# A change to a kernel

A Trainium2 kernel in raw Bass. Each change is traced through the code before it is run; then its result is given, and at the end why.

## The inputs

From the reference program:

~~~python
D_MODEL = 1024
BATCH = 1
SEQ = 256
DEPTH = 2
GRID_W = 64
CTX_LEN = 256
A_HEAD_DIM = 64
A_HEADS = D_MODEL // (2 * A_HEAD_DIM)
A_KV_HEADS = A_HEADS // 4
WINDOW = 128
A_BLOCK = WINDOW
ROPE_BASE = 10000.0
ROPE_AXIS = A_HEAD_DIM // 2
B_DV = 64
B_DK = B_DV // 2
B_HEADS = D_MODEL // (4 * B_DV)
GLA_RANK = 16
GLA_TAU = 16.0
GLA_CHUNK = 16
C_DH = 64
C_HEADS = D_MODEL // (4 * C_DH)
MLSTM_CHUNK = 64
MLSTM_CONV = 3
A_OUT = A_HEADS * A_HEAD_DIM
A_KV = A_KV_HEADS * A_HEAD_DIM
B_KW = B_HEADS * B_DK
B_VW = B_HEADS * B_DV
C_W = C_HEADS * C_DH
MIX_WIDTH = A_OUT + B_VW + C_W
IN_SPLITS = (A_OUT, A_KV, A_KV, B_KW, B_KW, B_VW, B_VW, GLA_RANK, GLA_RANK, C_W, C_W, C_W, 4 * C_HEADS, C_W)
IN_WIDTH = A_OUT + 2 * A_KV + 2 * B_KW + 2 * B_VW + 2 * GLA_RANK + 4 * C_W + 4 * C_HEADS
D_FF = 2816
FFN_RES = 0.5
N_MOD = 9
EPS = 1e-6
kernel_name = 'hybrid_headgroup_diffusion_block'
_drawn_inputs = setup_inputs
def setup_inputs(seed: int = 0) -> dict:
    key = jax.random.key(seed)
    ks = jax.random.split(key, 24)
    def nrm(k, shape, s):
        return jax.random.normal(k, shape, jnp.float32) * s
    n_l = DEPTH
    return {
        'x': nrm(ks[0], (BATCH, SEQ, D_MODEL), 1.0),
        'c': nrm(ks[1], (BATCH, D_MODEL), 1.0),
        'ctx': nrm(ks[2], (BATCH, CTX_LEN, D_MODEL), 1.0),
        'c_ctx': nrm(ks[3], (D_MODEL,), 1.0),
        'ada_w': nrm(ks[4], (n_l, D_MODEL, N_MOD * D_MODEL), D_MODEL ** -0.5),
        'ada_b': nrm(ks[5], (n_l, N_MOD * D_MODEL), 0.02),
        'norm_g': 1.0 + nrm(ks[6], (n_l, 6, D_MODEL), 0.02),
        'ffn1_wg': nrm(ks[7], (n_l, D_MODEL, D_FF), D_MODEL ** -0.5),
        'ffn1_wu': nrm(ks[8], (n_l, D_MODEL, D_FF), D_MODEL ** -0.5),
        'ffn1_wd': nrm(ks[9], (n_l, D_FF, D_MODEL), D_FF ** -0.5),
        'ffn2_wg': nrm(ks[10], (n_l, D_MODEL, D_FF), D_MODEL ** -0.5),
        'ffn2_wu': nrm(ks[11], (n_l, D_MODEL, D_FF), D_MODEL ** -0.5),
        'ffn2_wd': nrm(ks[12], (n_l, D_FF, D_MODEL), D_FF ** -0.5),
        'w_in': nrm(ks[13], (n_l, D_MODEL, IN_WIDTH), D_MODEL ** -0.5),
        'b_in': nrm(ks[14], (n_l, IN_WIDTH), 0.02),
        'w_out': nrm(ks[15], (n_l, MIX_WIDTH, D_MODEL), MIX_WIDTH ** -0.5),
        'attn_sink': nrm(ks[16], (n_l, A_HEADS), 0.5),
        'gla_w_alpha': nrm(ks[17], (n_l, 2, GLA_RANK, B_KW), GLA_RANK ** -0.5),
        'gla_b_alpha': nrm(ks[18], (n_l, 2, B_KW), 0.1),
        'gla_norm': 1.0 + nrm(ks[19], (n_l, B_VW), 0.02),
        'mlstm_conv': nrm(ks[20], (n_l, MLSTM_CONV, 2 * C_W), MLSTM_CONV ** -0.5),
        'mlstm_f_bias': jnp.linspace(3.0, 6.0, C_HEADS, dtype=jnp.float32) + nrm(ks[21], (n_l, 2, C_HEADS), 0.1),
        'mlstm_norm': 1.0 + nrm(ks[22], (n_l, C_W), 0.02),
    }
def setup_inputs(seed=0):
    import zlib
    import numpy as np
    out = dict(_drawn_inputs(seed))
    spreads = {}
    factors = {}
    for name, (base, spread) in spreads.items():
        noise = np.random.default_rng([zlib.crc32(name.encode()), seed]).standard_normal(out[name].shape)
        drawn = base * np.exp(spread * noise) if base else spread * noise
        out[name] = jnp.asarray(drawn.astype(out[name].dtype))
    for name, factor in factors.items():
        out[name] = (out[name] * factor).astype(out[name].dtype)
    return out
~~~

## The kernel

This version passes the check below. Parts that the changes do not touch are left out, as marked.

~~~python
import math
from contextlib import ExitStack
import concourse.bass as bass
from concourse import mybir
ALU = mybir.AluOpType
ACT = mybir.ActivationFunctionType
F32 = mybir.dt.float32
F32R = mybir.dt.float32r
U32 = mybir.dt.uint32
AX_X = mybir.AxisListType.X
P = 128
DM = 1024
KT = DM // P
LAT = 256
CTX = 256
TOK = LAT + CTX
TT = TOK // P
DEPTH = 2
D_FF = 2816
# ... lines 20 to 27 stand in the diff
C_HEADS, C_DIM = 4, 64
RANK, TAU = 16, 16.0
FFN_RES = 0.5
# ... lines 31 to 38 left out
T_Q, T_GQ, T_GG, T_OG, T_MQ, T_MV, T_K, T_V, T_GK, T_GV, T_SMALL = 0, 4, 5, 7, 9, 13, 15, 16, 17, 18, 20
# ... lines 40 to 45 left out
V_GLAN = V_CONV + 12
V_MLN = V_GLAN + 2
V_BA = V_MLN + 2
N_VEC2 = V_BA + 2
# ... lines 50 to 52 left out
for _j, _col in enumerate(TILE_COLS):
    if BIAS_RUNS and BIAS_RUNS[-1][1] + P * BIAS_RUNS[-1][2] == _col:
# ... lines 55 to 60 stand in the diff
        for q in range(2):
            units += [(f"gu{q}", layer, 2 * KT * P)] * FT
            units += [(f"dn{q}", layer, FT // 2 * P)] * (2 * KT)
# ... lines 64 to 68 left out
def hybrid_block_kernel(nc, x, c, ctx_in, c_ctx, ada_w, ada_b, norm_g, ffn1_wg, ffn1_wu, ffn1_wd, ffn2_wg, ffn2_wu,
# ... lines 70 to 72 left out
    with ExitStack() as stack:
# ... lines 74 to 78 left out
        def own(name, shape, dt=F32):
            offset = cursor[0]
            cursor[0] += sized(shape, dt)
            return place(name, shape, dt, offset)
        def overlay(start, size, tensors):
            made, offset = [], start
            for name, shape, dt in tensors:
                made.append(place(name, shape, dt, offset))
                offset += sized(shape, dt)
            assert offset <= start + size, (tensors[0][0], offset - start, size)
            return made
        ROWB = KT * TOK * 4
        H = own("H", [P, KT, TOK])
        U_AT, U_SIZE = cursor[0], 2 * ROWB
        cursor[0] += U_SIZE
        HT_AT, HT_SIZE = cursor[0], 2 * FT * TOK * 4
        cursor[0] += HT_SIZE
        raw = [own(f"raw{s}", [P, 2 * KT * P]) for s in range(2)]
# ... lines 97 to 103 stand in the diff
        rstd = own("rstd", [P, TOK])
# ... lines 105 to 125 stand in the diff
             ("vm_tok", [P, TT, C_HEADS, C_DIM + 1], F32), ("y_tok", [P, TT, DM], F32), ("rot", [P, P], F32),
# ... lines 127 to 146 left out
        (g_f, g_i, g_b, g_max, wc0, wc1, xg0, xg1, a_col, em_col, c_den) = overlay(U_AT, U_SIZE, [
# ... lines 148 to 150 left out
        w_c, xg = [wc0, wc1], [xg0, xg1]
# ... lines 152 to 158 stand in the diff
        hi_ready = [sem(f"hi_ready{s}") for s in range(2)]
        lo_ready = [sem(f"lo_ready{s}") for s in range(2)]
# ... lines 161 to 172 stand in the diff
        POST = ("y_ready", "ysq_ready", "ysq_added", "ss_done", "ss_rms", "ss_rstd", "y_scaled", "h_added")
        MIX = ("proj_ready", "v_turned", "v_ready", "vm_ready", "rot_done", "rope_step", "swap_done",
# ... lines 175 to 182 left out
        post = {n: sem(n) for n in POST}
        mixer = {n: sem(n) for n in MIX}
        def wait(eng, semaphore, value):
            if not (isinstance(value, int) and value <= 0):
                eng.wait_ge(semaphore, value)
        def steps(eng, count, body):
            for i in range(count):
                body(i)
        def split_hi(act, n, i=0, per=1):
            if n >= len(units):
                return
            s, k, size = n % 2, n // 2 + per * i, units[n][2]
            act.wait_ge(raw_loaded[s], 32 * k + 32)
            wait(act, unit_used[s], k)
            nc.scalar.activation(w_hi[s][:, 0:size], raw[s][:, 0:size], ACT.Copy).then_inc(hi_ready[s], 1)
        def split_lo(dve, n, i=0, per=1):
            if n >= len(units):
                return
            s, k, size = n % 2, n // 2 + per * i, units[n][2]
            dve.wait_ge(hi_ready[s], k + 1)
            nc.vector.tensor_tensor(w_lo[s][:, 0:size], raw[s][:, 0:size], w_hi[s][:, 0:size].bitcast(F32),
                                    ALU.subtract).then_inc(lo_ready[s], 1)
# ... lines 205 to 209 left out
        def unit_done(eng, n0, i, per, j):
            eng.wait_ge(unit_used[(n0 + j) % 2], (n0 + j) // 2 + i * (per // 2) + 1)
        def products(acc, wh, wl, xh, xl, first, last):
            nc.tensor.matmul(acc, wh, xh, start=first, stop=False)
            nc.tensor.matmul(acc, wh, xl, start=False, stop=False)
# ... lines 215 to 230 stand in the diff
            first_unit.setdefault((kind, layer), n)
        def width(layer, part):
            return LAT if layer == DEPTH - 1 and part > 0 else TOK
        block = stack.enter_context(nc.Block())
        @block.sync
        def _(sp):
            sp.dma_start(rows_c[0:KT, :], c.rearrange("a (k p) -> (a k) p", p=P)).then_inc(c_loaded, 16)
            sp.dma_start(rows_c[KT:2 * KT, :], c_ctx.rearrange("(k p) -> k p", p=P)).then_inc(c_loaded, 16)
# ... lines 239 to 247 stand in the diff
                def body(i):
                    for j in range(2):
                        s, k = (n0 + j) % 2, (n0 + j) // 2 + i
                        wait(sp, lo_ready[s], k)
                        for w in range(2):
                            sp.dma_start(raw[s][:, w * DM:(w + 1) * DM].rearrange("p (k c) -> p k c", k=KT),
                                         src[w][:, :, bass.ds(i * (2 * P) + j * P, P)]).then_inc(raw_loaded[s], 16)
                steps(sp, FT // 2, body)
            def down(layer, q):
                n0 = first_unit[f"dn{q}", layer]
                src = ffn_w[q][2][layer].rearrange("(k p) d -> p k d", p=P)
                half = FT // 2
                def body(i):
                    for j in range(2):
                        s, k = (n0 + j) % 2, (n0 + j) // 2 + i
                        wait(sp, lo_ready[s], k)
                        dst = raw[s][:, 0:half * P].rearrange("p (k c) -> p k c", k=half)
                        for k0, k1 in ((0, 6), (6, half)):
                            sp.dma_start(dst[:, k0:k1, :], src[:, j * half + k0:j * half + k1, bass.ds(i * P, P)])\
                                .then_inc(raw_loaded[s], 16)
# ... lines 268 to 274 left out
            for layer in range(DEPTH):
                gate_up(layer, 0)
                down(layer, 0)
                src = w_in[layer].rearrange("(k p) f -> p k f", p=P)
# ... lines 279 to 281 left out
                src = w_out[layer].rearrange("(k p) f -> p k f", p=P)
# ... lines 283 to 285 left out
                down(layer, 1)
            for t in range(LAT // P):
                sp.wait_ge(out_copied, 2 * t + 2)
                sp.dma_start(out[0, t * P:(t + 1) * P, :], Y_ffn[:, 2 * t:2 * t + 2, :].rearrange("p a b -> p (a b)"))\
                    .then_inc(out_stored, 16)
# ... lines 291 to 307 stand in the diff
                    nc.gpsimd.memset(rows_v[2 * la + 1][:], 0.0).then_inc(rows_cleared, 1)
                pool.wait_ge(rows_cleared, 2 * DEPTH)
                for la in range(DEPTH):
                    v1, v2, b = rows_v[2 * la], rows_v[2 * la + 1], b_in[la]
                    parts = [(v1[0:MOD_TILES, :], ada_b[la].rearrange("(j p) -> j p", p=P)),
# ... lines 313 to 340 left out
            def gla(layer):
# ... lines 342 to 355 left out
                for lev in range(len(LEVELS)):
# ... lines 357 to 359 left out
                    wait(pool, m["gla_mm"], B_HEADS * (lev - 1))
                    nc.gpsimd.tensor_tensor(gla_kq[lev % 2][:, 0, 0:T], proj[:, T_GK, 0:T], gla_x[lev % 2][:, 0, 0:T],
                                            ALU.mult).then_inc(m["gla_k"], 1)
# ... lines 363 to 396 stand in the diff
                    else:
                        act.wait_ge(post["h_added"], KT * (z - 1) + k + 1)
# ... lines 399 to 404 stand in the diff
                        part = tmp_b[k % 2][:, st * LAT:(st + 1) * LAT]
                        ins = nc.scalar.activation(part, part, ACT.Identity, bias=mod[layer][:, 3 * q, k, st:st + 1],
                                                   scale=mod[layer][:, 3 * q + 1, k, st:st + 1])
                    ins.then_inc(norm["moded"], 1)
                    act.wait_ge(norm["moded"], KT * z + k + 1)
                    nc.scalar.activation(u_hi[:, k, 0:T], tmp_b[k % 2][:, 0:T], ACT.Copy).then_inc(norm["uhi_ready"], 1)
# ... lines 411 to 416 stand in the diff
                        unit_done(act, n0, i, 2, j)
                        wait(act, gated["prod_ready"], FT * g + f - 1)
                        nc.scalar.activation(tmp_a[j][:, 0:T], bank[2 * j][:, 0:T], ACT.Silu).then_inc(gated["silu_ready"], 1)
# ... lines 420 to 425 stand in the diff
                nc.scalar.activation(tmp_a[b][:, 0:T], bank[4 + b][:, 0:T], ACT.Square).then_inc(post["ysq_ready"], 1)
            def down(layer, q, z, T):
                n0 = first_unit[f"dn{q}", layer]
                def body(i):
                    for t in range(2):
                        for j in range(2):
                            ahead = 2 * t + j + 1
                            ahead_of(split_hi, act, n0, i, 4, ahead)
                        unit_done(act, n0, i, 4, 2 * t + 1)
                        post_tile(Y_ffn, z, 2 * i + t, t, T)
# ... lines 436 to 557 left out
            def turn_y(layer, m, T):
                for f in range(KT):
                    if f < 4:
                        act.wait_ge(m["yt_turned"], f + 1)
                        src = bank[f][:, 0:T]
                    else:
                        act.wait_ge(m["yt_full"], f - 3)
                        src = tmp_b[f % 2][:, 0:T]
                    nc.scalar.activation(u_hi[:, f, 0:T], src, ACT.Copy).then_inc(m["yt_hi"], 1)
            def project_out(layer, z, T):
                n0 = first_unit["out", layer]
                for t in range(KT):
                    if t % 2 == 0:
                        split_hi(act, n0 + t // 2 + 1)
                    unit_done(act, n0, 0, 2, t // 2)
                    post_tile(Y_mix, z, t, t % 2, T)
                mean_root(T, post["ss_done"], post["ss_rms"], z + 1)
# ... lines 575 to 589 stand in the diff
                gate_up(layer, 0, 2 * layer, TOK)
                down(layer, 0, z, TOK)
                norm_in(layer, 1, z + 1, TOK)
# ... lines 593 to 602 left out
            for t in range(LAT // P):
                for g in range(2):
                    act.wait_ge(out_turned, 2 * t + g + 1)
                    nc.scalar.activation(Y_ffn[:, 2 * t + g, :], bank[2 * t + g][:], ACT.Copy).then_inc(out_copied, 1)
        @block.vector
        def _(dve):
            def invert(need, need_count, ready, ready_count, T):
                dve.wait_ge(need, need_count)
# ... lines 611 to 617 stand in the diff
                                            ALU.subtract).then_inc(norm["u_ready"], 1)
                for k in range(KT):
                    wait(dve, norm["u_ready"], KT * z + k - 1)
                    nc.vector.tensor_tensor(tmp_b[k % 2][:, 0:T], H[:, k, 0:T], rstd[:, 0:T], ALU.mult)\
                        .then_inc(norm["scaled"], 1)
# ... lines 623 to 628 stand in the diff
                    for j in range(2):
                        f = 2 * i + j
                        ahead_of(split_lo, dve, n0, i, 2, j + 1)
                        dve.wait_ge(gated["silu_ready"], FT * g + f + 1)
                        wait(dve, gated["ht_ready"], FT * g + f - 1)
                        nc.vector.tensor_tensor(tmp_b[j][:, 0:T], bank[2 * j + 1][:, 0:T], tmp_a[j][:, 0:T],
                                                ALU.mult).then_inc(gated["prod_ready"], 1)
# ... lines 636 to 641 stand in the diff
                if first:
                    ins = nc.vector.tensor_copy(sq_sum[:, 0:T], tmp_a[b][:, 0:T])
                else:
                    dve.wait_ge(post["ysq_added"], KT * z + t)
                    ins = nc.vector.tensor_tensor(sq_sum[:, 0:T], sq_sum[:, 0:T], tmp_a[b][:, 0:T], ALU.add)
# ... lines 647 to 652 stand in the diff
                        .then_inc(post["y_scaled"], 1)
                scale(0)
                for k in range(KT):
                    if k + 1 < KT:
                        scale(k + 1)
                    dve.wait_ge(post["y_scaled"], KT * z + k + 1)
                    for st in range(T // LAT):
                        cols = slice(st * LAT, (st + 1) * LAT)
                        ins = nc.vector.scalar_tensor_tensor(H[:, k, cols], tmp_b[k % 2][:, cols],
                                                             mod[layer][:, 3 * q + 2, k, st:st + 1], H[:, k, cols],
                                                             ALU.mult, ALU.add)
                    ins.then_inc(post["h_added"], 1)
            def down(layer, q, z, T):
                n0 = first_unit[f"dn{q}", layer]
                def body(i):
                    for t in range(2):
                        for j in range(2):
# ... lines 670 to 701 stand in the diff
                    nc.vector.tensor_copy(vm_tok[:, 2 * g:2 * g + 2, :, 0:C_DIM],
# ... lines 703 to 913 left out
                    def step(ins):
                        nonlocal n
                        n += 1
                        ins.then_inc(m["hid_step"], 1)
                        dve.wait_ge(m["hid_step"], n)
# ... lines 919 to 953 left out
            def turn_y(layer, m, T):
# ... lines 955 to 959 left out
                for f in range(4, KT):
# ... lines 961 to 963 left out
                    gain = V_GLAN + f - 4
# ... lines 965 to 973 left out
            def project_out(layer, z, T):
                n0 = first_unit["out", layer]
                for t in range(KT):
# ... lines 977 to 1002 stand in the diff
                T = width(layer, 1)
                attention(layer, m, T // P)
                gla(layer, m, T)
# ... lines 1006 to 1014 left out
        def _(pe):
            def begin(n, i=0, per=1):
# ... lines 1017 to 1059 stand in the diff
                    for j in range(2):
# ... lines 1061 to 1066 stand in the diff
                        for w, k in turns:
                            if first and w == 0:
                                pe.wait_ge(norm["u_ready"], KT * z + k + 1)
# ... lines 1070 to 1086 stand in the diff
                half = FT // 2
                def body(i):
                    for t in range(2):
                        wait(pe, post["ysq_ready"], KT * z + 2 * i + t - 1)
                        for j in range(2):
                            s = begin(n0 + 2 * t + j, i, 2)
                            for k in range(half):
                                f = j * half + k
# ... lines 1095 to 1103 stand in the diff
                n0 = first_unit["in", layer]
# ... lines 1105 to 1110 stand in the diff
                        for k in range(KT):
# ... lines 1112 to 1175 left out
                def values(i):
                    qb, h = i // A_HEADS, i % A_HEADS
                    first_tile = 0 if qb < 2 else 2
                    n = TT - first_tile
                    g = h // (A_HEADS // A_GROUPS)
                    pe.wait_ge(m["pt_ready"], i + 1)
                    wait(pe, m["o_ready"], i - 1)
                    for cc in range(n):
                        last = nc.tensor.matmul(bank[6 + i % 2][:, 0:A_DIM], probs_t[i % 2][:, cc, :],
                                                v_tok[:, first_tile + cc, g * A_DIM:(g + 1) * A_DIM], start=(cc == 0), stop=(cc == n - 1))
                    last.then_inc(m["pv_done"], 1)
# ... lines 1187 to 1296 left out
            nc.tensor.transpose(bank[0][:, 0:2 * KT], rows_c[:], ident[0:2 * KT, 0:2 * KT]).then_inc(c_turned, 1)
            pe.wait_ge(x_loaded, 32)
            pe.wait_ge(c_ready, 1)
            for k in range(KT):
                wait(pe, x_copied, k - 3)
# ... lines 1302 to 1320 stand in the diff
                project(layer, m, z + 1)
                T = width(layer, 1)
                attention(layer, m, T // P)
                gla(layer, m, T)
# ... lines 1325 to 1342 left out
    ident = np.eye(P, dtype=np.float32)
# ... lines 1344 to 1380 left out
        args.append(nc.dram_tensor(name, a.shape, _mybir.dt.from_np(a.dtype), kind="ExternalInput").ap())
# ... lines 1382 to 1388 left out
~~~

## The check

Each version is built for the chip and then run in the instruction-level simulator with its race detector on. The run must end, and the outputs must be finite and agree with the reference within bounds. A version can fail by a data race, a semaphore race, a deadlock, NaN or inf, wrong values, a read of memory that it has not written, or a refusal by the build. The simulator fills memory that was never written with NaN and refuses most reads of bytes that still belong to an earlier tile. The race detector takes semaphore waits and drains, with what follows from them, as order. Queue order serves between TensorE's matmuls and transposes, except in the row-tile case below; on another engine it does not order a compute instruction's write after an earlier compute instruction's read, whatever the distance. It also counts as data races, when nothing orders them, two engines on one PSUM bank and 32-partition quadrant, reads included; two matmuls from different row tiles of one tiling mode into one bank and quadrant; and two Pool instructions in which different Q7 cores both read or both write the same 16 partitions, the cores being counted from each operand's start partition. A wait on an engine's compute instruction covers its earlier compute instructions. Most reads of SBUF or PSUM bytes last written under another tensor's name are refused, padding included.

## Change 1, to the kernel above

~~~diff
--- before.py
+++ after.py
@@ -20,8 +20,12 @@
 FT = D_FF // P
 N_MOD = 9
 MOD_TILES = N_MOD * KT
-FIRST_GROUPS = 5
-FIRST_TILES = 4 * FIRST_GROUPS
+BLOCK = 4 * P
+QUARTERS = 4
+ADA_ORDER = ([(0, b) for b in (0, 2, 1, 3)] + [(0, b) for b in range(4, 2 * N_MOD)] + [(1, b) for b in range(2 * N_MOD)])
+FIRST_BLOCKS = 4
+BESIDE = {(0, 0): (4, 15), (0, 1): (19, 30)}
+TURN = {0: (15, 17), 1: (17, 19), 2: (30, 32), 3: (32, 34), 4: (34, 36)}
 EPS = 1e-6
 A_HEADS, A_DIM, A_GROUPS = 8, 64, 2
 B_HEADS, B_DK, B_DV = 4, 32, 64
@@ -55,6 +59,11 @@
         BIAS_RUNS[-1][2] += 1
     else:
         BIAS_RUNS.append([_j, _col, 1])
+def blocks_before(layer, mods):
+    return 1 + max(o for o, (la, b) in enumerate(ADA_ORDER) if la == layer and b // 2 in mods)
+MODS_BEFORE = [blocks_before(z // 3, (3 * (z % 3), 3 * (z % 3) + 1)) for z in range(3 * DEPTH)]
+MODS_BEFORE_POST = [blocks_before(z // 3, (3 * (z % 3) + 2,)) for z in range(3 * DEPTH)]
+COLUMNS_FREE = [FIRST_BLOCKS] + [TURN[z - 1][1] for z in range(1, 3 * DEPTH)]
 def weight_units():
     units = []
     for layer in range(DEPTH):
@@ -97,7 +106,9 @@
         w_hi = [own(f"w_hi{s}", [P, 2 * KT * P], F32R) for s in range(2)]
         w_lo = [own(f"w_lo{s}", [P, 2 * KT * P], F32R) for s in range(2)]
         ADA_AT = cursor[0]
-        ada_slot = [own(f"ada_slot{s}", [P, KT, P]) for s in range(2)]
+        ada_slot = [own(f"ada_slot{s}", [P, KT // QUARTERS, BLOCK]) for s in range(2)]
+        ada_row = own("ada_row", [P, BLOCK])
+        pick = own("pick", [P, 2])
         tmp_a = [own(f"tmp_a{i}", [P, TOK]) for i in range(2)]
         tmp_b = [own(f"tmp_b{i}", [P, TOK]) for i in range(2)]
         sq_sum = tmp_b[0]
@@ -105,21 +116,20 @@
         ident = own("ident", [P, P])
         ones = own("ones", [P, P])
         mod = [own(f"mod{la}", [P, N_MOD, KT, 2]) for la in range(DEPTH)]
-        vec1 = [own(f"vec1_{la}", [P, MOD_TILES + 6 * KT]) for la in range(DEPTH)]
+        vec1 = [own(f"vec1_{la}", [P, 2, MOD_TILES]) for la in range(DEPTH)]
         vec2 = [own(f"vec2_{la}", [P, N_VEC2]) for la in range(DEPTH)]
-        silu_c = own("silu_c", [P, 2 * KT])
+        silu_c = own("silu_c", [P, 2 * KT + 30])
         eps_col = own("eps_col", [P, 1])
         assert cursor[0] <= nc.sbuf_top, (cursor[0], nc.sbuf_top)
         u_hi, u_lo = overlay(U_AT, U_SIZE, [("u_hi", [P, KT, TOK], F32R), ("u_lo", [P, KT, TOK], F32R)])
         ht_hi, ht_lo = overlay(HT_AT, HT_SIZE, [("ht_hi", [P, FT, TOK], F32R), ("ht_lo", [P, FT, TOK], F32R)])
         (Y_ffn,) = overlay(U_AT, U_SIZE, [("Y_ffn", [P, KT, TOK], F32)])
         (Y_mix,) = overlay(HT_AT, HT_SIZE, [("Y_mix", [P, KT, TOK], F32)])
-        (first_u,) = overlay(U_AT, U_SIZE, [("ada_first_u", [P, KT, 4 * P], F32)])
         (rows_x, rows_c, *rest) = overlay(HT_AT, HT_SIZE, [
             ("rows_x", [P, TT, DM], F32), ("rows_c", [2 * KT, P], F32),
             *((f"rows_v{i}", [P, P], F32) for i in range(2 * DEPTH)),
-            *((f"ada_first{g}", [P, KT, 4 * P], F32) for g in range(FIRST_GROUPS - 1))])
-        rows_v, ada_first = rest[:2 * DEPTH], rest[2 * DEPTH:] + [first_u]
+            *((f"ada_first{g}", [P, KT, BLOCK], F32) for g in range(FIRST_BLOCKS))])
+        rows_v, ada_first = rest[:2 * DEPTH], rest[2 * DEPTH:]
         (proj, v_tok, vm_tok, y_tok, rot, swap, cos, sin, band, level_mask, w_alpha, sink, gate_sel, f_bias,
          gla_cross) = overlay(HT_AT, HT_SIZE, [
              ("proj", [P, N_PROJ, TOK], F32), ("v_tok", [P, TT, 3 * P], F32),
@@ -152,7 +162,7 @@
         ln_c, ln_sq, ln_s = overlay(U_AT, U_SIZE, [
             ("ln_c", [P, TT * 4, 64], F32), ("ln_sq", [P, TT * 4, 64], F32), ("ln_s", [P, 4, TT * 4], F32)])
         bank = [stack.enter_context(nc.psum_tensor(f"bank{i}", [P, 512], F32)) for i in range(8)]
-        mod_acc = bank[6][:, 0:2 * MOD_TILES]
+        ada_acc = bank[6]
         def sem(name):
             return stack.enter_context(nc.semaphore(name))
         raw_loaded = [sem(f"raw_loaded{s}") for s in range(2)]
@@ -161,12 +171,13 @@
         unit_used = [sem(f"unit_used{s}") for s in range(2)]
         ada_loaded = [sem(f"ada_loaded{s}") for s in range(2)]
         ada_used = [sem(f"ada_used{s}") for s in range(2)]
-        first_loaded = [sem(f"first_loaded{g}") for g in range(FIRST_GROUPS)]
-        first_used = sem("first_used")
+        first_loaded = [sem(f"first_loaded{g}") for g in range(FIRST_BLOCKS)]
+        ada_summed, ada_rows, ada_turned, mod_part, mod_done, pick_ready, tables = (
+            sem(n) for n in ("ada_summed", "ada_rows", "ada_turned", "mod_part", "mod_done", "pick_ready", "tables"))
         (c_loaded, x_loaded, ones_ready, eps_ready, rows_cleared, rows_loaded, c_silu, c_turned, c_ready, x_turned, x_copied,
-         rows_turned, vec_ready, mod_step, out_turned, out_copied, out_stored, mix_cleared, mix_loaded) = (
+         rows_turned, vec_ready, out_turned, out_copied, out_stored, mix_cleared, mix_loaded) = (
             sem(n) for n in ("c_loaded", "x_loaded", "ones_ready", "eps_ready", "rows_cleared", "rows_loaded", "c_silu",
-                             "c_turned", "c_ready", "x_turned", "x_copied", "rows_turned", "vec_ready", "mod_step",
+                             "c_turned", "c_ready", "x_turned", "x_copied", "rows_turned", "vec_ready",
                              "out_turned", "out_copied", "out_stored", "mix_cleared", "mix_loaded"))
         NORM = ("sq_ready", "sq_used", "rms_ready", "rstd_ready", "scaled", "moded", "uhi_ready", "u_ready")
         GATED = ("silu_ready", "prod_ready", "hthi_ready", "ht_ready")
@@ -215,16 +226,11 @@
             return nc.tensor.matmul(acc, wl, xh, start=False, stop=last)
         def tile_of(buf, at, k):
             return buf[:, at + k * P:at + (k + 1) * P]
-        ada_parts = {}
-        place_in_order = 0
-        for name, la, j0, count in ((("beside", 0, 0), 0, FIRST_TILES, 2 * FT), ("down", 0, FIRST_TILES + 2 * FT, KT),
-                                    (("turn", 0), 1, 0, KT), (("turn", 1), 1, KT, KT), (("beside", 0, 1), 1, 2 * KT, FT),
-                                    (("apart", 1), 1, 2 * KT + FT, 12), (("beside", 1, 0), 1, 2 * KT + FT + 12, FT)):
-            ada_parts[name] = (la, j0, count, place_in_order)
-            place_in_order += count
-        def ada_done(name):
-            return ada_parts[name][2] + ada_parts[name][3]
-        assert place_in_order == DEPTH * MOD_TILES - FIRST_TILES
+        def columns(o):
+            return bank[7] if FIRST_BLOCKS <= o and any(a <= o < b for a, b in BESIDE.values()) else bank[3]
+        def quarter(o, r):
+            n = QUARTERS * (o - FIRST_BLOCKS) + r
+            return n % 2, n // 2
         ffn_w = {0: (ffn1_wg, ffn1_wu, ffn1_wd), 1: (ffn2_wg, ffn2_wu, ffn2_wd)}
         first_unit = {}
         for n, (kind, layer, _) in enumerate(units):
@@ -239,9 +245,10 @@
             sp.dma_start(ident[:], k_ident).then_inc(c_loaded, 16)
             sp.dma_start(rows_x[:, 0:2, :], x.rearrange("a (t p) d -> p (a t) d", p=P)).then_inc(x_loaded, 16)
             sp.dma_start(rows_x[:, 2:4, :], ctx_in.rearrange("a (t p) d -> p (a t) d", p=P)).then_inc(x_loaded, 16)
-            for g in range(FIRST_GROUPS):
-                sp.dma_start(ada_first[g][:], ada_w[0].rearrange("(k p) f -> p k f", p=P)[:, :, g * 4 * P:(g + 1) * 4 * P])\
-                    .then_inc(first_loaded[g], 16)
+            for o in range(FIRST_BLOCKS):
+                b = ADA_ORDER[o][1]
+                sp.dma_start(ada_first[o][:], ada_w[0].rearrange("(k p) f -> p k f", p=P)[:, :, b * BLOCK:(b + 1) * BLOCK])\
+                    .then_inc(first_loaded[o], 16)
             def gate_up(layer, q):
                 n0 = first_unit[f"gu{q}", layer]
                 src = [w[layer].rearrange("(k p) f -> p k f", p=P) for w in ffn_w[q][0:2]]
@@ -291,17 +298,16 @@
             sp.wait_ge(out_stored, 16 * (LAT // P))
         @block.gpsimd
         def _(pool):
-            def ada(layer, j, order, k):
-                s = order % 2
-                wait(pool, ada_used[s], k)
+            def ada(o, r):
+                layer, b = ADA_ORDER[o]
+                slot, k = quarter(o, r)
+                wait(pool, ada_used[slot], k)
                 src = ada_w[layer].rearrange("(k p) f -> p k f", p=P)
-                pool.dma_start(ada_slot[s][:], src[:, :, bass.ds(j * P, P)]).then_inc(ada_loaded[s], 16)
-            def ada_run(name):
-                layer, j0, count, order = ada_parts[name]
-                def body(i):
-                    for t in range(2):
-                        ada(layer, i * 2 + (j0 + t), order + t, order // 2 + i)
-                steps(pool, count // 2, body)
+                pool.dma_start(ada_slot[slot][:], src[:, 2 * r:2 * r + 2, b * BLOCK:(b + 1) * BLOCK]).then_inc(ada_loaded[slot], 16)
+            def ada_run(part):
+                for o in range(*part):
+                    for r in range(QUARTERS):
+                        ada(o, r)
             def vectors():
                 for la in range(DEPTH):
                     nc.gpsimd.memset(rows_v[2 * la][:], 0.0).then_inc(rows_cleared, 1)
@@ -363,34 +369,43 @@
             nc.gpsimd.memset(ones[:], 1.0).then_inc(ones_ready, 1)
             nc.gpsimd.memset(eps_col[:], EPS).then_inc(eps_ready, 1)
             vectors()
-            for layer in range(DEPTH):
-                if layer == 0:
-                    ada_run(("beside", 0, 0))
-                    ada_run("down")
-                    ada_run(("turn", 0))
-                    mixer_constants(0)
-                    gla(0)
-                    la, j0, count, order = ada_parts["turn", 1]
-                    pool.wait_ge(mixer["y_tok_ready"], 2 * (TOK // LAT))
-                    for t in range(count):
-                        if t == 2:
-                            pool.wait_ge(post["ss_done"], 2)
-                            for name in MIX:
-                                nc.gpsimd.sem_clear(mixer[name])
-                        ada(la, j0 + t, order + t, (order + t) // 2)
-                    ada_run(("beside", 0, 1))
-                else:
-                    ada_run(("apart", 1))
-                    ada_run(("beside", 1, 0))
-                    mixer_constants(1)
-                    gla(1)
+            ada_run(BESIDE[0, 0])
+            ada_run(TURN[0])
+            mixer_constants(0)
+            gla(0)
+            pool.wait_ge(mixer["y_tok_ready"], 2 * (TOK // LAT))
+            ada(TURN[1][0], 0)
+            ada(TURN[1][0], 1)
+            pool.wait_ge(post["ss_done"], 2)
+            for name in MIX:
+                nc.gpsimd.sem_clear(mixer[name])
+            ada(TURN[1][0], 2)
+            ada(TURN[1][0], 3)
+            ada_run((TURN[1][0] + 1, TURN[1][1]))
+            ada_run(BESIDE[0, 1])
+            ada_run(TURN[2])
+            ada_run(TURN[3])
+            mixer_constants(1)
+            gla(1)
+            pool.wait_ge(mixer["y_tok_ready"], 2)
+            ada_run(TURN[4])
         @block.scalar
         def _(act):
             def mean_root(T, need, ready, need_count):
                 act.wait_ge(need, need_count)
                 nc.scalar.activation(rstd[:, 0:T], bank[7][:, 0:T], ACT.Sqrt, bias=eps_col[:], scale=1.0 / DM)\
                     .then_inc(ready, 1)
+            def ada_row_out(o):
+                if o < FIRST_BLOCKS:
+                    act.wait_ge(ada_summed, o + 1)
+                else:
+                    slot, n = quarter(o, QUARTERS - 1)
+                    act.wait_ge(ada_used[slot], n + 1)
+                wait(act, ada_turned, o)
+                nc.scalar.activation(ada_row[:], ada_acc[:], ACT.Copy).then_inc(ada_rows, 1)
             def norm_in(layer, q, z, T):
+                if z - 1 in TURN:
+                    ada_row_out(TURN[z - 1][0])
                 for k in range(KT):
                     if z == 0:
                         act.wait_ge(x_copied, k + 1)
@@ -399,6 +414,12 @@
                     wait(act, norm["sq_used"], KT * z + k - 1)
                     nc.scalar.activation(tmp_a[k % 2][:, 0:T], H[:, k, 0:T], ACT.Square).then_inc(norm["sq_ready"], 1)
                 mean_root(T, norm["sq_used"], norm["rms_ready"], KT * z + KT)
+                if z == 0:
+                    vectors()
+                    for o in range(FIRST_BLOCKS):
+                        ada_row_out(o)
+                if z - 1 in TURN:
+                    ada_row_out(TURN[z - 1][0] + 1)
                 for k in range(KT):
                     act.wait_ge(norm["scaled"], KT * z + k + 1)
                     for st in range(T // LAT):
@@ -411,6 +432,8 @@
             def gate_up(layer, q, g, T):
                 n0 = first_unit[f"gu{q}", layer]
                 def body(i):
+                    if (layer, q) in BESIDE and i >= 1:
+                        ada_row_out(BESIDE[layer, q][0] + i - 1)
                     for j in range(2):
                         f = 2 * i + j
                         ahead_of(split_hi, act, n0, i, 2, j + 1)
@@ -420,6 +443,8 @@
                         act.wait_ge(gated["prod_ready"], FT * g + f + 1)
                         nc.scalar.activation(ht_hi[:, f, 0:T], tmp_b[j][:, 0:T], ACT.Copy).then_inc(gated["hthi_ready"], 1)
                 steps(act, FT // 2, body)
+                if (layer, q) in BESIDE:
+                    ada_row_out(BESIDE[layer, q][1] - 1)
             def post_tile(dst, z, t, b, T):
                 nc.scalar.activation(dst[:, t, 0:T], bank[4 + b][:, 0:T], ACT.Copy).then_inc(post["y_ready"], 1)
                 wait(act, post["ysq_added"], KT * z + t - 1)
@@ -575,15 +600,23 @@
             act.wait_ge(c_loaded, 48)
             nc.scalar.activation(rows_c[:], rows_c[:], ACT.Silu).then_inc(c_silu, 1)
             act.wait_ge(c_turned, 1)
-            nc.scalar.activation(silu_c[:], bank[0][:, 0:2 * KT], ACT.Copy).then_inc(c_ready, 1)
+            nc.scalar.activation(silu_c[:, 0:2 * KT].rearrange("p (k s) -> p s k", s=2),
+                                 bank[0][:, 0:2 * KT].rearrange("p (s k) -> p s k", s=2), ACT.Copy).then_inc(c_ready, 1)
             for k in range(KT):
                 act.wait_ge(x_turned, k + 1)
                 nc.scalar.activation(H[:, k, :], bank[k % 4][:], ACT.Copy).then_inc(x_copied, 1)
-            act.wait_ge(rows_turned, 2 * DEPTH)
-            for la in range(DEPTH):
-                nc.scalar.activation(vec1[la][:], bank[4][:, la * P:la * P + MOD_TILES + 6 * KT], ACT.Copy).then_inc(vec_ready, 1)
-                nc.scalar.activation(vec2[la][:], bank[4][:, (2 + la) * P:(2 + la) * P + N_VEC2], ACT.Copy).then_inc(vec_ready, 1)
-            split_hi(act, 0)
+            def vectors():
+                act.wait_ge(rows_turned, 2 * DEPTH)
+                for la in range(DEPTH):
+                    nc.scalar.activation(vec1[la][:, 0, :], bank[4][:, la * P:la * P + MOD_TILES], ACT.Copy).then_inc(vec_ready, 1)
+                    for q in range(3):
+                        for kind in (1, 2):
+                            at = (3 * q + kind) * KT
+                            row = la * P + MOD_TILES + (2 * q + kind - 1) * KT
+                            nc.scalar.activation(vec1[la][:, 1, at:at + KT], bank[4][:, row:row + KT], ACT.Copy,
+                                                 scale=FFN_RES if kind == 2 and q != 1 else 1.0).then_inc(vec_ready, 1)
+                    nc.scalar.activation(vec2[la][:], bank[4][:, (2 + la) * P:(2 + la) * P + N_VEC2], ACT.Copy).then_inc(vec_ready, 1)
+                split_hi(act, 0)
             for layer in range(DEPTH):
                 m, z = mixer, 3 * layer
                 norm_in(layer, 0, z, TOK)
@@ -611,7 +644,15 @@
                 nc.vector.reciprocal(rstd[:, 0:T], rstd[:, 0:T]).then_inc(ready, 1)
                 dve.wait_ge(ready, ready_count)
             def norm_in(layer, q, z, T):
+                if z - 1 in TURN:
+                    modulation(TURN[z - 1][0])
                 invert(norm["rms_ready"], z + 1, norm["rstd_ready"], z + 1, T)
+                if z == 0:
+                    mod_tables()
+                    split_lo(dve, 0)
+                    for o in range(FIRST_BLOCKS):
+                        modulation(o)
+                dve.wait_ge(mod_done, MODS_BEFORE[z])
                 def low(k):
                     dve.wait_ge(norm["uhi_ready"], KT * z + k + 1)
                     nc.vector.tensor_tensor(u_lo[:, k, 0:T], tmp_b[k % 2][:, 0:T], u_hi[:, k, 0:T].bitcast(F32),
@@ -623,6 +664,8 @@
                     if k >= 1:
                         low(k - 1)
                 low(KT - 1)
+                if z - 1 in TURN:
+                    modulation(TURN[z - 1][0] + 1)
             def gate_up(layer, q, g, T):
                 n0 = first_unit[f"gu{q}", layer]
                 def body(i):
@@ -636,6 +679,8 @@
                         dve.wait_ge(gated["hthi_ready"], FT * g + f + 1)
                         nc.vector.tensor_tensor(ht_lo[:, f, 0:T], tmp_b[j][:, 0:T], ht_hi[:, f, 0:T].bitcast(F32),
                                                 ALU.subtract).then_inc(gated["ht_ready"], 1)
+                        if (layer, q) in BESIDE and i >= 1 and j == 0:
+                            modulation(BESIDE[layer, q][0] + i - 1)
                 steps(dve, FT // 2, body)
             def add_squares(z, t, b, T, first):
                 dve.wait_ge(post["ysq_ready"], KT * z + t + 1)
@@ -647,6 +692,7 @@
                 ins.then_inc(post["ysq_added"], 1)
             def post_norm(layer, q, z, T, Y):
                 invert(post["ss_rms"], z + 1, post["ss_rstd"], z + 1, T)
+                dve.wait_ge(mod_done, MODS_BEFORE_POST[z])
                 def scale(k):
                     wait(dve, post["h_added"], KT * z + k - 1)
                     nc.vector.tensor_tensor(tmp_b[k % 2][:, 0:T], Y[:, k, 0:T], rstd[:, 0:T], ALU.mult)\
@@ -670,32 +716,28 @@
                             ahead = 2 * t + j + 1
                             ahead_of(split_lo, dve, n0, i, 4, ahead)
                         add_squares(z, 2 * i + t, t, T, isinstance(i, int) and i + t == 0)
+                        if i + t == 0 and (layer, q) in BESIDE:
+                            modulation(BESIDE[layer, q][1] - 1)
                 steps(dve, KT // 2, body)
-            def modulation(layer, m0, m1, done_tiles, before):
-                dve.wait_ge(first_used, FIRST_TILES)
-                for s in range(2):
-                    wait(dve, ada_used[s], done_tiles // 2)
-                dve.wait_ge(vec_ready, 2 * DEPTH)
-                n = [before]
-                def step(ins):
-                    n[0] += 1
-                    ins.then_inc(mod_step, 1)
-                acc = mod_acc.rearrange("p (m k s) -> p m k s", k=KT, s=2)
-                for mm in range(m0, m1):
-                    bias = vec1[layer][:, mm * KT:(mm + 1) * KT].unsqueeze(2).to_broadcast([P, KT, 2])
-                    step(nc.vector.tensor_tensor(mod[layer][:, mm, :, :], acc[:, mm, :, :], bias, ALU.add))
-                dve.wait_ge(mod_step, n[0])
-                for mm in range(m0, m1):
-                    q, kind = mm // 3, mm % 3
-                    if kind == 0:
-                        continue
-                    row = MOD_TILES + (2 * q + kind - 1) * KT
-                    gain = vec1[layer][:, row:row + KT].unsqueeze(2).to_broadcast([P, KT, 2])
-                    this = mod[layer][:, mm, :, :]
-                    number, op = (1.0, ALU.add) if kind == 1 else ((1.0 if q == 1 else FFN_RES), ALU.mult)
-                    step(nc.vector.scalar_tensor_tensor(this, this, number, gain, op, ALU.mult))
-                dve.wait_ge(mod_step, n[0])
-                return n[0]
+            def mod_tables():
+                dve.wait_ge(vec_ready, 8 * DEPTH)
+                for la in range(DEPTH):
+                    for mm in (1, 4, 7):
+                        bias = vec1[la][:, 0, mm * KT:(mm + 1) * KT]
+                        nc.vector.tensor_scalar(bias, bias, 1.0, None, ALU.add).then_inc(tables, 1)
+                    for mm in (0, 3, 6):
+                        nc.vector.memset(vec1[la][:, 1, mm * KT:(mm + 1) * KT], 1.0).then_inc(tables, 1)
+                dve.wait_ge(tables, 6 * DEPTH)
+            def modulation(o):
+                layer, b = ADA_ORDER[o]
+                at = b // 2 * KT + b % 2 * 4
+                bias, gain = (vec1[layer][:, w, at:at + 4].unsqueeze(2).to_broadcast([P, 4, 2]) for w in range(2))
+                this = mod[layer][:, b // 2, b % 2 * 4:b % 2 * 4 + 4, :]
+                dve.wait_ge(ada_turned, o + 1)
+                nc.vector.tensor_tensor(this, columns(o)[:, 0:8].rearrange("p (k s) -> p k s", s=2), bias, ALU.add)\
+                    .then_inc(mod_part, 1)
+                dve.wait_ge(mod_part, o + 1)
+                nc.vector.tensor_tensor(this, this, gain, ALU.mult).then_inc(mod_done, 1)
             def attention(layer, m, NQ):
                 for g in range(2):
                     dve.wait_ge(m["v_turned"], TT + g + 1)
@@ -977,26 +1019,15 @@
                     if t % 2 == 0:
                         split_lo(dve, n0 + t // 2 + 1)
                     add_squares(z, t, t % 2, T, t == 0)
-            split_lo(dve, 0)
+            dve.wait_ge(c_loaded, 48)
+            nc.vector.tensor_reduce(pick[:], ident[:].rearrange("p (j r) -> p r j", j=4)[:, 0:2, :], AX_X, ALU.add).then_inc(pick_ready, 1)
             for layer in range(DEPTH):
                 m, z = mixer, 3 * layer
-                if layer == 0:
-                    done = modulation(0, 0, 2, 0, 0)
-                else:
-                    done = modulation(1, 1, 3, ada_done(("apart", 1)), done)
                 norm_in(layer, 0, z, TOK)
                 gate_up(layer, 0, 2 * layer, TOK)
-                if layer == 0:
-                    done = modulation(0, 2, 8, ada_done(("beside", 0, 0)), done)
-                else:
-                    modulation(1, 3, 9, ada_done(("beside", 1, 0)), done)
                 down(layer, 0, z, TOK)
-                if layer == 0:
-                    done = modulation(0, 8, 9, ada_done("down"), done)
                 post_norm(layer, 0, z, TOK, Y_ffn)
                 norm_in(layer, 1, z + 1, TOK)
-                if layer == 0:
-                    done = modulation(1, 0, 1, ada_done(("turn", 0)), done)
                 n0 = first_unit["in", layer]
                 for u in range(N_PROJ // 2 + 1):
                     split_lo(dve, n0 + u + 1)
@@ -1017,43 +1048,50 @@
                 s, k = n % 2, n // 2 + per * i
                 pe.wait_ge(lo_ready[s], k + 1)
                 return s
-            def ada_tile(j, order, k):
-                s = order % 2
-                pe.wait_ge(ada_loaded[s], 16 * k + 16)
-                for kk in range(KT):
-                    last = nc.tensor.matmul(mod_acc[:, bass.ds(j * 2, 2)], ada_slot[s][:, kk, :], silu_c[:, kk:2 * KT:KT],
-                                            start=(kk == 0), stop=(kk == KT - 1))
-                last.then_inc(ada_used[s], 1)
-            def ada_run(name):
-                _, j0, count, order = ada_parts[name]
-                def body(i):
-                    for t in range(2):
-                        ada_tile(i * 2 + (j0 + t), order + t, order // 2 + i)
-                steps(pe, count // 2, body)
-            def first_tile(j):
-                g, t = j // 4, j % 4
-                pe.wait_ge(first_loaded[g], 16)
-                for kk in range(KT):
-                    last = nc.tensor.matmul(mod_acc[:, 2 * j:2 * j + 2], ada_first[g][:, kk, t * P:(t + 1) * P],
-                                            silu_c[:, kk:2 * KT:KT], start=(kk == 0), stop=(kk == KT - 1))
-                last.then_inc(first_used, 1)
-            def turn_tiles(z, first, count):
-                if ("turn", z) in ada_parts:
-                    _, j0, _, order = ada_parts["turn", z]
-                    if z == 0:
-                        pe.wait_ge(mod_step, 14)
-                    for t in range(first, first + count):
-                        ada_tile(j0 + t, order + t, (order + t) // 2)
+            def ada_quarter(o, r):
+                slot, n = quarter(o, r)
+                pe.wait_ge(ada_loaded[slot], 16 * n + 16)
+                if r == 0:
+                    pe.wait_ge(ada_rows, o)
+                for kk in range(2):
+                    k = 2 * r + kk
+                    lane = 32 * (k % 4)
+                    last = nc.tensor.matmul(ada_acc[lane:lane + 32, :], silu_c[:, 2 * k:2 * k + 32], ada_slot[slot][:, kk, :],
+                                            start=(k < 4), stop=(k >= 4))
+                last.then_inc(ada_used[slot], 1)
+            def ada_quarters(o, rs):
+                for r in rs:
+                    ada_quarter(o, r)
+            def first_block(o):
+                pe.wait_ge(first_loaded[o], 16)
+                wait(pe, ada_rows, o)
+                for k in range(KT):
+                    lane = 32 * (k % 4)
+                    last = nc.tensor.matmul(ada_acc[lane:lane + 32, :], silu_c[:, 2 * k:2 * k + 32], ada_first[o][:, k, :],
+                                            start=(k < 4), stop=(k >= 4))
+                last.then_inc(ada_summed, 1)
+            def turn_block(o):
+                pe.wait_ge(ada_rows, o + 1)
+                wait(pe, mod_part, o)
+                for t in range(4):
+                    last = nc.tensor.matmul(columns(o)[:, 2 * t:2 * t + 2], ada_row[:, t * P:(t + 1) * P], pick[:, 0:2],
+                                            start=True, stop=True)
+                last.then_inc(ada_turned, 1)
             def norm_in(z, T):
                 for k in range(KT):
                     pe.wait_ge(norm["sq_ready"], KT * z + k + 1)
                     nc.tensor.matmul(bank[7][:, 0:T], ones[:], tmp_a[k % 2][:, 0:T], start=(k == 0), stop=(k == KT - 1))\
                         .then_inc(norm["sq_used"], 1)
-                    if z == 0 and k % 2 == 0:
-                        first_tile(FIRST_TILES - 4 + k // 2)
-                    if k % 2 == 1:
-                        turn_tiles(z - 1, 2 + k // 2, 1)
-                turn_tiles(z - 1, 6, 2)
+                    if z - 1 in TURN:
+                        o = TURN[z - 1][0]
+                        if k == 3:
+                            turn_block(o)
+                        if k == 1 or k == 5:
+                            ada_quarters(o + 1, (k // 4,))
+                if z - 1 in TURN:
+                    o = TURN[z - 1][0] + 1
+                    ada_quarters(o, (2, 3))
+                    turn_block(o)
             def gate_up(layer, q, g, z, T):
                 n0 = first_unit[f"gu{q}", layer]
                 def body(i):
@@ -1061,6 +1099,8 @@
                         f = 2 * i + j
                         s = begin(n0 + j, i)
                         wait(pe, gated["prod_ready"], FT * g + f - 1)
+                        if f == 1:
+                            pe.wait_ge(mod_part, COLUMNS_FREE[z])
                         first = isinstance(i, int) and i + j == 0
                         turns = [(w, k) for k in range(KT) for w in range(2)] if first else \
                             [(w, k) for w in range(2) for k in range(KT)]
@@ -1070,17 +1110,19 @@
                             last = products(bank[2 * j + w][:, 0:T], tile_of(w_hi[s], w * DM, k), tile_of(w_lo[s], w * DM, k),
                                             u_hi[:, k, 0:T], u_lo[:, k, 0:T], k == 0, k == KT - 1)
                         last.then_inc(unit_used[s], 1)
-                        if ("beside", layer, q) in ada_parts:
-                            _, j0, count, order = ada_parts["beside", layer, q]
-                            per = count // FT
-                            for t in range(per):
-                                o = order + j * per + t
-                                ada_tile(i * (2 * per) + (j0 + j * per + t), o, o // 2 + i * per)
+                        if (layer, q) in BESIDE:
+                            o = BESIDE[layer, q][0] + i
+                            if j == 0 and i >= 1:
+                                turn_block(o - 1)
+                            ada_quarters(o, (2 * j, 2 * j + 1))
                 steps(pe, FT // 2, body)
             def sum_squares(z, T):
+                if z in TURN:
+                    ada_quarters(TURN[z][0], (0, 1))
                 pe.wait_ge(post["ysq_added"], KT * z + KT)
                 nc.tensor.matmul(bank[7][:, 0:T], ones[:], sq_sum[:, 0:T], start=True, stop=True).then_inc(post["ss_done"], 1)
-                turn_tiles(z, 0, 2)
+                if z in TURN:
+                    ada_quarters(TURN[z][0], (2, 3))
             def down(layer, q, g, z, T):
                 n0 = first_unit[f"dn{q}", layer]
                 pe.wait_ge(gated["ht_ready"], FT * g + FT)
@@ -1095,9 +1137,8 @@
                                 last = products(bank[4 + t][:, 0:T], tile_of(w_hi[s], 0, k), tile_of(w_lo[s], 0, k),
                                                 ht_hi[:, f, 0:T], ht_lo[:, f, 0:T], f == 0, f == FT - 1)
                             last.then_inc(unit_used[s], 1)
-                        if (layer, q) == (0, 0):
-                            _, j0, _, order = ada_parts["down"]
-                            ada_tile(i * 2 + (j0 + t), order + t, order // 2 + i)
+                        if i + t == 0 and (layer, q) in BESIDE:
+                            turn_block(BESIDE[layer, q][1] - 1)
                 steps(pe, KT // 2, body)
                 sum_squares(z, T)
             def project(layer, m, z):
@@ -1105,6 +1146,8 @@
                 for u in range(N_PROJ // 2 + 1):
                     s = begin(n0 + u)
                     wait(pe, m["proj_ready"], 2 * u - 2)
+                    if u == 1:
+                        pe.wait_ge(mod_part, COLUMNS_FREE[z])
                     for t in range(2 * u, min(2 * u + 2, N_PROJ)):
                         T = width(layer, 1) if t < LAT_ONLY else TOK
                         rows = P if t < T_SMALL else GATE_ROW + 4 * C_HEADS
@@ -1302,19 +1345,23 @@
                 for tt in range(TT):
                     last = nc.tensor.transpose(bank[k % 4][:, tt * P:(tt + 1) * P], rows_x[:, tt, k * P:(k + 1) * P], ident[:])
                 last.then_inc(x_turned, 1)
-            for j in range(FIRST_TILES - 4):
-                first_tile(j)
+            pe.wait_ge(ones_ready, 1)
+            norm_in(0, TOK)
             pe.wait_ge(rows_loaded, 16 * DEPTH * (8 + len(BIAS_RUNS)))
             for la in range(DEPTH):
                 for v in range(2):
                     at = (2 * v + la) * P
                     nc.tensor.transpose(bank[4][:, at:at + P], rows_v[2 * la + v][:], ident[:]).then_inc(rows_turned, 1)
-            pe.wait_ge(ones_ready, 1)
+            pe.wait_ge(pick_ready, 1)
+            first_block(0)
+            for o in range(1, FIRST_BLOCKS):
+                first_block(o)
+                turn_block(o - 1)
+            turn_block(FIRST_BLOCKS - 1)
             for layer in range(DEPTH):
                 m, z = mixer, 3 * layer
-                if ("apart", layer) in ada_parts:
-                    ada_run(("apart", layer))
-                norm_in(z, TOK)
+                if layer > 0:
+                    norm_in(z, TOK)
                 gate_up(layer, 0, 2 * layer, z, TOK)
                 down(layer, 0, 2 * layer, z, TOK)
                 norm_in(z + 1, TOK)
~~~

### Trace

1. The hunks, in the diff's order.
   - Constants: `FIRST_GROUPS` goes; 36 blocks of 512 columns follow `ADA_ORDER`, split into first 4, `BESIDE` and `TURN`.
   - `MODS_BEFORE`, `MODS_BEFORE_POST`, `COLUMNS_FREE`: wait counts.
   - SBUF: `ada_slot` reshaped; `ada_row` and `pick` new; `vec1` becomes `[P, 2, 72]`; `silu_c` goes from 16 to 46 columns; four `ada_first` in the HT overlay.
   - PSUM: `ada_acc` is bank 6; `columns(o)` is bank 3 or 7.
   - Semaphores: `ada_summed`, `ada_rows`, `ada_turned`, `mod_part`, `mod_done`, `pick_ready`, `tables`.
   - SP loads the 4 first blocks; Pool loads quarters.
   - ACT: `ada_row_out`, a permuted `silu_c` copy, a `vectors` function.
   - DVE: `pick`, `mod_tables`, `modulation`.
   - PE: `first_block`, `ada_quarter`, `turn_block`, and new placements of them.

2. Space. `ada_slot` is 2·2·512·4 = 8192 bytes, as 2·8·128·4 was. New are `ada_row` 2048, `pick` 8, `vec1` +192 (2·(576−480)) and `silu_c` +120.
   The printed own tensors sum to 16384 (H) + 32768 (U) + 90112 (HT) + 49152 (raw, w_hi, w_lo) + 8192 + 2048 + 8 + 8192 (tmp) + 2048 (rstd) + 1024 (ident, ones) + 1152 (mod) + 1152 (vec1) + 184 + 4 = 212420, plus `vec2`.
   `N_VEC2` rests partly on left-out lines; near 39 columns it gives 312 bytes, so about 212732. The Trainium skill's SBUF page gives about 208 KiB usable, 212992 bytes. It fits narrowly on that reading; the padding in `sized` and the exact `nc.sbuf_top` are not printed.
   The HT overlay needs 16384 + 512 + 2048 + 65536 = 84480 of 90112, which fits.

3. Block counts. `MODS_BEFORE[0]` covers mods 0 and 1, blocks 0 to 3, orders 0 to 3, so 4; `norm_in` at z = 0 runs four `modulation` calls first. `MODS_BEFORE_POST[0]` is 6 (orders 4, 5), and `BESIDE[0, 0]` brings 15. z = 1 needs 10 and z = 2 needs 16, against 17 done after `TURN[0]`. z = 2's post needs 18, against 19. z = 3 needs 22 and its post 24, with 30 done. z = 4 needs 28. z = 5 needs 34, exactly what `TURN[3]` ends at; its post needs 36, which `TURN[4]` supplies. No wait exceeds what earlier code supplies.

4. `vec_ready` and `tables`. Each layer makes 1 + 6 + 1 = 8 increments, so `dve.wait_ge(vec_ready, 8 * DEPTH)` meets 16. `tables` gets 3 + 3 per layer, 12 in all, and the wait is 12. The scale columns are mm = 1, 2, 4, 5, 7, 8 from ACT and mm = 0, 3, 6 by memset, so all 72 gains are written.

5. Does the handshake in `gate_up` cycle? At i = 1, ACT waits `ada_used` for quarter 3 of order 4, which PE issued at i = 0, j = 1. PE at i = 1, j = 0 runs its products, then `turn_block(4)` waits `ada_rows` 5, which ACT gives before its silu. DVE reaches `modulation(4)` after j = 0's `ht_ready`. The last trip, i = 10, turns order 13. Order 14 is turned in `down` at i + t = 0, after ACT's trailing `ada_row_out(14)`. Nothing waits backwards.

6. The turn path at z = 1. PE issues order 15's quarters in `sum_squares`; ACT copies at the start of `norm_in`; PE turns it at k = 3; DVE's `modulation(15)` stands before `invert`. ACT's square at k = 3 needs of PE only `sq_used` up to 2, which PE supplies before the turn. Order 16 follows: quarters 0 and 1 at k = 1 and 5, the rest after the loop, and its row copy comes after `mean_root`. It closes with `wait(pe, mod_part, o)`.

7. PSUM banks. Bank 3 carries x transposes, then `columns` for orders 0 to 3. `turn_block(0)` waits `ada_rows` 1, and that ACT instruction follows every `x_copied` copy. Before `gate_up`'s products use bank 3, `f == 1` waits `mod_part` 4. Bank 7 holds `BESIDE` columns; the squares sum waits a later DVE `ysq_added`, after `modulation(14)` has read it. Bank 6 is rewritten only after `ada_rows`. These are ordered.

8. Accumulation in bank 6. For k = 0 to 3, lanes 0, 32, 64, 96 start with `start=True`; k = 4 to 7 add to the same quadrants. The Trainium skill's PSUM page gives clearing per bank and quadrant, so the four sums do not clear one another. Each stationary operand has 32 columns, so all 32 rows of a lane are written.

9. `pick`. `ident` viewed as `p (j r) -> p r j` with j = 4 has r of 32; summing j for r = 0, 1 gives ones at partitions p with p % 32 = r. The read waits `c_loaded` 48, all three loads. It selects rows 0, 1, 32, 33, 64, 65, 96 and 97 and multiplies the other 120 rows by zero. That is harmless only if those rows are finite.

10. Who writes what the other rows come from? The stationary operand is `silu_c[:, 2 * k:2 * k + 32]`. At k = 0 it is columns 0 to 31, at k = 3 columns 6 to 37, at k = 7 columns 14 to 45. The printed writer is `nc.scalar.activation(silu_c[:, 0:2 * KT].rearrange("p (k s) -> p s k", s=2)`, which covers columns 0 to 15 only. Columns 16 to 45 need another writer.

11. Search for one. `silu_c` was `[P, 2 * KT]` before, and no added line writes past column 15. Pool's start shows memsets of `ones` and `eps_col`, then `vectors()`. ACT's start and DVE's start (`pick` alone) write nothing there. SP's opening loads target `rows_c`, `ident`, `rows_x` and `ada_first`; PE cannot write SBUF. An unchanged whole-tensor fill in a left-out part would be the only escape, but the opening of each writing engine is printed and holds none. `silu_c` is an `own` tensor at its own offset, so no overlay supplies the bytes either. The suspicion stands.

12. Consequence. `first_block(0)` at k = 0 reads columns 16 to 31 of all 128 partitions, never written. With NaN fill, output rows 16 to 31 of lane 0 become NaN; ACT copies them into `ada_row`; `turn_block` multiplies them by the zeros of `pick`, and NaN times zero is NaN, so every `mod` value would be NaN too. The unwritten read is the earliest event and happens on every schedule, since all four first blocks must run before `mod_done` reaches 4.

13. Weighing. The waits, bank sharing and counts traced above close; space is narrow but forecast to fit. The certain fault is the 30 padding columns of `silu_c` that no instruction fills. The forecast is a failure on the read of never-written memory in `first_block(0)`; NaN on the way is the same fault seen one instruction later.

Verdict before the run: it reads memory that it has not written, or goes out of bounds (chance of passing: 4 in 100).

### Result

The version failed with a data race.

~~~text
RaceCondition: Single-core race (core 0)
READ(eps_col_74) without proper synchronization with prior op WRITE(eps_col_74) which is Pool instruction #6, but this READ is only synchronized with Pool instructions through #5.
Prior Instruction I-707 :  PL Memset out=[dt.float32@eps_col_74_set:[[1, 128], [1, 1]]] mode=Const constant=897988541  update:S[eps_ready]++1
Current Instruction I-1229 : ACT Activation wait:S[sq_used]>=8 out=[dt.float32@rstd_64_set:[[512, 128], [1, 512]]] in=[dt.float32@bank7_set:[[512, 128], [1, 512]], dt.float32@eps_col_74_set:[[1, 128], [1, 1]], 0.0009765625, 0] func=ActivationFunctionType.Sqrt  update:S[rms_ready]++1
~~~

## Trying a fix

The message sets Pool's memset of `eps_col` (I-707, Pool instruction #6, increment of `eps_ready`) against the Sqrt in `mean_root` (I-1229, waiting `sq_used` >= 8). ACT is ordered only through Pool's #5, likely the memset of `ones`, by way of PE's `ones_ready` wait and `sq_used`. No printed line waits on `eps_ready`. Before, ACT waited `rows_turned` ahead of `norm_in`, and the row loads behind it follow Pool's memsets. The change moved that wait into `vectors()`, after the first `mean_root`. ACT needs one direct wait on `eps_ready`; at its start it covers every `mean_root`. Steps 10 to 12 name a second unordered dependence: columns 16 to 45 of `silu_c` lack a printed writer, so they need a fill that PE waits for before `first_block(0)`.

~~~diff
--- before.py
+++ after.py
@@ -598,4 +598,5 @@
                     post_tile(Y_mix, z, t, t % 2, T)
                 mean_root(T, post["ss_done"], post["ss_rms"], z + 1)
+            act.wait_ge(eps_ready, 1)
             act.wait_ge(c_loaded, 48)
             nc.scalar.activation(rows_c[:], rows_c[:], ACT.Silu).then_inc(c_silu, 1)
@@ -1020,4 +1021,5 @@
                         split_lo(dve, n0 + t // 2 + 1)
                     add_squares(z, t, t % 2, T, t == 0)
+            nc.vector.memset(silu_c[:, 2 * KT:2 * KT + 30], 0.0).then_inc(pick_ready, 1)
             dve.wait_ge(c_loaded, 48)
             nc.vector.tensor_reduce(pick[:], ident[:].rearrange("p (j r) -> p r j", j=4)[:, 0:2, :], AX_X, ALU.add).then_inc(pick_ready, 1)
@@ -1353,5 +1355,5 @@
                     at = (2 * v + la) * P
                     nc.tensor.transpose(bank[4][:, at:at + P], rows_v[2 * la + v][:], ident[:]).then_inc(rows_turned, 1)
-            pe.wait_ge(pick_ready, 1)
+            pe.wait_ge(pick_ready, 2)
             first_block(0)
             for o in range(1, FIRST_BLOCKS):
~~~

The `eps_ready` wait orders every later Sqrt after the memset, and Pool reaches that memset without needing ACT. Vector's zero fill covers exactly 30 columns, disjoint from ACT's 16, and `pick_ready` now counts two increments before any block product. Padding rows become finite, so the zeros of `pick` remove them. No space is added. The remaining risk is a hidden bank 6 or bank 3 race around the mixer, whose lines are largely left out. Chance of passing: 72 in 100.

The patched version passed the check.

The pass confirms the missing order on `eps_col`; the patched version was not run on a chip. The patch cures it and keeps the change's blocks, turns and early `norm_in(0, TOK)`. Its `eps_ready` wait gives up only ACT's freedom to start its opening work before the memset, since the wait could also stand just before the first Sqrt. The `silu_c` fill was not tested alone. "A second unordered dependence" misnames it: a write was missing, not an order.

## Why change 1 failed

The rule that decides is the check's: waits and drains, with what follows from them, give order. A wait on a compute instruction covers its engine's earlier compute instructions, not the next one, so knowing `ones` says nothing of `eps_col`.

One chain that protected the Sqrt before was this: ACT's wait on `rows_turned`, PE's wait on `rows_loaded`, and Pool's `pool.wait_ge(rows_cleared, 2 * DEPTH)`, whose memsets follow that of `eps_col`. The instructions that start the row loads after that last wait stand in left-out lines, so this link is read from the printed wait and the list of loads that follows it.

The Trainium skill's overview also calls unsynchronized access a real hazard. Whether a chip would read a stale epsilon was not run. The memset directly follows that of `ones`, and eight squares and matmuls precede the Sqrt, so it is likely to land first, but nothing guarantees it.

The trace in hindsight. No step asked what `mean_root` reads; step 6 names it only as a place in ACT's order. Step 1 noted "a `vectors` function" on ACT without asking which waits moved with it, and step 11 named the memsets of `ones` and `eps_col` only to rule them out as writers of `silu_c`. The printed `bias=eps_col[:]`, PE's `pe.wait_ge(ones_ready, 1)` followed by `norm_in(0, TOK)`, and the moved `act.wait_ge(rows_turned, 2 * DEPTH)` were enough to show the race.

Step 12 is wrong to call the unwritten read the earliest event, and step 13 ranks on it: PE issues `first_block(0)` after `norm_in(0, TOK)` and after waiting on `rows_loaded` and `pick_ready`, while the Sqrt needs only `sq_used` 8.

The second fault, the unwritten columns 16 to 45 of `silu_c`, agrees with the printed code, but its failure was not run. The patched version fills those columns on the Vector engine, and PE's wait for `pick_ready` 2 orders the fill before `first_block(0)`.

To carry over. When a change moves a wait later or an instruction ahead of it, list every constant the moved instruction reads, such as a bias column, and find the wait that still covers its write. A wait on the memset just before it covers nothing later.
